# A change to a kernel

A Trainium2 kernel in raw Bass. Each change is traced through the code before it is run; then its result is given, and at the end why.

## The inputs

From the reference program:

~~~python
D_MODEL = 1024
BATCH = 1
SEQ = 1024
DEPTH = 1
HEAD_DIM = 64
DSA_HEADS = 8
IDX_HEADS = 8
IDX_DIM = 64
TOPK_MAX = 256
SWA_HEADS = 8
SWA_KV_HEADS = 2
WINDOW = 128
BLOCK = 128
MEM_TOKENS = 256
MEM_HEADS = 4
MEM_HEAD_DIM = D_MODEL // MEM_HEADS
D_MIX = (DSA_HEADS + SWA_HEADS) * HEAD_DIM
D_FF = 4 * D_MODEL
ROPE_THETA = 10000.0
LN_EPS = 1e-5
DEEPNORM_ALPHA = (2.0 * DEPTH) ** 0.25
DEEPNORM_BETA = (8.0 * DEPTH) ** -0.25
IN_SIZES = (DSA_HEADS * HEAD_DIM, HEAD_DIM, HEAD_DIM,
            IDX_HEADS * IDX_DIM, IDX_DIM, IDX_HEADS,
            SWA_HEADS * HEAD_DIM, SWA_KV_HEADS * HEAD_DIM, SWA_KV_HEADS * HEAD_DIM)
IN_COLS = sum(IN_SIZES)
kernel_name = "hymba_dsa_swa_sink_deepnorm_layer"
_drawn_inputs = setup_inputs
def setup_inputs(seed: int = 0) -> dict:
    key = jax.random.key(seed)
    ks = jax.random.split(key, 20)
    f32 = jnp.float32
    n = lambda k, shape, s: jax.random.normal(k, shape, f32) * s
    x = n(ks[0], (BATCH, SEQ, D_MODEL), 1.0)
    mem = n(ks[1], (BATCH, MEM_TOKENS, D_MODEL), 1.0)
    positions = jnp.broadcast_to(jnp.arange(SEQ, dtype=jnp.int32)[None, :], (BATCH, SEQ))
    return {
        "x": x,
        "mem": mem,
        "positions": positions,
        "w_in": n(ks[2], (DEPTH, D_MODEL, IN_COLS), D_MODEL ** -0.5),
        "b_in": n(ks[3], (DEPTH, IN_COLS), 0.01),
        "swa_sinks": n(ks[4], (DEPTH, SWA_HEADS), 0.5),
        "w_o": n(ks[5], (DEPTH, D_MIX, D_MODEL), D_MIX ** -0.5 * DEEPNORM_BETA),
        "ln1_g": 1.0 + n(ks[6], (DEPTH, D_MODEL), 0.02),
        "ln1_b": n(ks[7], (DEPTH, D_MODEL), 0.02),
        "wq_mem": n(ks[8], (DEPTH, D_MODEL, D_MODEL), D_MODEL ** -0.5),
        "wk_mem": n(ks[9], (DEPTH, D_MODEL, D_MODEL), D_MODEL ** -0.5),
        "wv_mem": n(ks[10], (DEPTH, D_MODEL, D_MODEL), D_MODEL ** -0.5),
        "wo_mem": n(ks[11], (DEPTH, D_MODEL, D_MODEL), D_MODEL ** -0.5 * DEEPNORM_BETA),
        "ln2_g": 1.0 + n(ks[12], (DEPTH, D_MODEL), 0.02),
        "ln2_b": n(ks[13], (DEPTH, D_MODEL), 0.02),
        "w_up": n(ks[14], (DEPTH, D_MODEL, D_FF), D_MODEL ** -0.5 * DEEPNORM_BETA),
        "w_down": n(ks[15], (DEPTH, D_FF, D_MODEL), D_FF ** -0.5 * DEEPNORM_BETA),
        "ln3_g": 1.0 + n(ks[16], (DEPTH, D_MODEL), 0.02),
        "ln3_b": n(ks[17], (DEPTH, D_MODEL), 0.02),
    }
def setup_inputs(seed=0):
    import zlib
    import numpy as np
    out = dict(_drawn_inputs(seed))
    spreads = {}
    factors = {'b_in': 8.0,
     'swa_sinks': 8.0,
     'ln1_g': 2.723,
     'ln1_b': 2.851,
     'ln2_g': 7.972,
     'ln2_b': 7.419,
     'ln3_g': 8.168,
     'ln3_b': 8.213}
    for name, (base, spread) in spreads.items():
        noise = np.random.default_rng([zlib.crc32(name.encode()), seed]).standard_normal(out[name].shape)
        drawn = base * np.exp(spread * noise) if base else spread * noise
        out[name] = __import__('jax').numpy.asarray(drawn.astype(out[name].dtype))
    for name, factor in factors.items():
        out[name] = (out[name] * factor).astype(out[name].dtype)
    return out
~~~

## The kernel

This version passes the check below. Parts that the changes do not touch are left out, as marked.

~~~python
import numpy as np
import concourse.bass as bass
from concourse import mybir
from concourse.alu_op_type import AluOpType as ALU
from contextlib import ExitStack
F32 = mybir.dt.float32
F32R = mybir.dt.float32r
I32 = mybir.dt.int32
U8 = mybir.dt.uint8
U16 = mybir.dt.uint16
BF16 = mybir.dt.bfloat16
ACT = mybir.ActivationFunctionType
AX = mybir.AxisListType
P = 128
# ... lines 15 to 17 left out
HEAD = 64
HEADS = 8
MEM = 256
MEM_HEADS = 4
MEM_HEAD = D // MEM_HEADS
TOPK = 256
NT = SEQ // P
NK = D // P
HALF = 512
ALPHA = 2.0 ** 0.25
LN_EPS = 1e-5
SCALE = HEAD ** -0.5
MEM_SCALE = MEM_HEAD ** -0.5
IDX_SCALE = (HEAD ** -0.5) * (HEADS ** -0.5)
MASKED = -1.0e30
FIRST_TOPK_TILE = TOPK // P
V_COLS = HEADS + HEAD + 2 * HEAD
# ... lines 35 to 61 left out
ROPE = rope_units()
N_HALVES = 2 * len(ROPE)
# ... lines 64 to 72 left out
ROT_IN_PSUM = range(max(INDEX_HALVES) // 2 + 1, len(ROPE) - 1)
ROT = HEAD // 2
# ... lines 75 to 80 left out
IDX = [(i, h) for i in INDEX_TILES for h in range(HEADS)]
def index_rows(v):
    if v not in INDEX_START:
        return range(0)
    return range(INDEX_START[v], INDEX_START[v] + HEADS)
def index_carried(v):
    return index_rows(v)[0:3] if v % 2 == 0 else range(0)
def index_own(v):
    return index_rows(v)[len(index_carried(v)):]
PAIR = 2
N_BAND = NT + FIRST_TOPK_TILE
BAND_HEADS = [(t, h) for t in range(N_BAND) for h in range(0, HEADS, PAIR)]
NS = len(BAND_HEADS)
PAIRS = HEADS // PAIR
DSA = [(i, h) for i in range(FIRST_TOPK_TILE, NT) for h in range(HEADS)]
ND = len(DSA)
BAND = 2 * P
def keys_of(t):
# ... lines 99 to 104 stand in the diff
A_MEM = A_ROPE + N_HALVES
A_ATT = A_MEM + 10 * MEM_HEADS
A_UP = A_ATT + NT - FIRST_TOPK_TILE
L_ATT = 0
L_GEMM = L_ATT + ND
L_DOWN = L_GEMM + 3 * 2 * NT
T_SWA = 0
T_DSA = []
_n = T_SWA + NS
for _i, _h in DSA:
    T_DSA.append(_n)
    _n += (_i + 4) // 4
T_O = _n
T_STAGE = T_O + 2 * NT
N_SEL = NT - FIRST_TOPK_TILE
WIDE = N_SEL - 3
EARLY = WIDE - 1
TOP_BIT = 30
# ... lines 123 to 145 left out
def product_steps():
    cost = [48, 48] + 4 * [12] + 4 * [12]
    total, at, steps = MEM_HEADS * sum(cost), 0, {}
    for use in range(10 * MEM_HEADS):
        pieces = (0, 1) if use % 10 < 2 else (None,)
        for piece in pieces:
            n = FIRST_PRODUCT + (NS - FIRST_PRODUCT) * at // total
# ... lines 153 to 160 left out
def last_uses():
    last = {}
    for r, (c, _, _) in enumerate(ROPE):
# ... lines 164 to 192 left out
def build_layer(nc, a):
    def place(name, shape, dtype, kb):
        return nc.alloc_sbuf_tensor_at(name, shape, dtype, offset=base + int(kb * 1024))
    base = (nc.sbuf_base + 63) // 64 * 64
    ctx = ExitStack()
    with ctx:
        def sem(name):
            return ctx.enter_context(nc.semaphore(name))
        def sems(name, n):
            return [sem(f"{name}{i}") for i in range(n)]
        raw = [place(f"raw{s}", [P, CHUNK], F32, 8 * s) for s in range(2)]
        w_at = [16, 32, 80, 96]
        w_hi = [place(f"w_hi{s}", [P, CHUNK], F32R, w_at[s]) for s in range(4)]
        w_lo = [place(f"w_lo{s}", [P, CHUNK], F32R, w_at[s] + 8) for s in range(4)]
        x_hi = place("x_hi", [P, NK, SEQ], F32R, 48)
        x_lo = place("x_lo", [P, NK, SEQ], F32R, 80)
        h_buf = place("h_buf", [P, NT, D], F32, 48)
        mem_hi = place("mem_hi", [P, NK, MEM], F32R, 80)
        mem_lo = place("mem_lo", [P, NK, MEM], F32R, 88)
        logit = [place(f"logit{s}", [P, SEQ], F32, 96 + 4 * s) for s in range(2)]
        prob_t = [place(f"prob_t{s}", [P, SEQ], F32, 104 + 4 * s) for s in range(2)]
        band_logit = [place(f"band_logit{s}", [P, PAIR * BAND], F32, 96 + 2 * s) for s in range(4)]
        band_prob_t = [place(f"band_prob_t{s}", [P, PAIR * BAND], F32, 104 + 2 * s) for s in range(4)]
        key_hi = [place(f"key_hi{j}", [P, SEQ], F32R, 112 + 8 * j) for j in range(4)]
        key_lo = [place(f"key_lo{j}", [P, SEQ], F32R, 116 + 8 * j) for j in range(4)]
        q_tile = [place(f"q_tile{s}", [P, HEADS, P], F32R, 144 + 4 * s) for s in range(3)]
        roped = [[place(f"roped{s}_{h}", [P, HALF], F32, (156, 191)[s] + 2 * h) for h in range(2)]
                 for s in range(2)]
        score, at = {}, 160.0
        for i in range(FIRST_TOPK_TILE, NT):
            score[i] = place(f"score{i}", [P, (i + 1) * P], F32, at)
            at += (i + 1) * P * 4 / 1024
        x_raw = [place(f"x_raw{k}", [P, SEQ], F32, (128 if k < 4 else 160) + 4 * (k % 4))
                 for k in range(NK)]
        pos_i = place("pos_i", [P, SEQ], I32, 144)
        angle = place("angle", [P, SEQ], F32, 112)
        turns = place("turns", [P, SEQ], F32, 116)
        b_v = place("b_v", [P, V_COLS], F32, 120)
        act_hi = place("act_hi", [P, NT, NK, P], F32R, 112)
        act_lo = place("act_lo", [P, NT, NK, P], F32R, 144)
# ... lines 233 to 238 stand in the diff
        mem_raw = place("mem_raw", [P, NK, MEM], F32, 120)
        kv_hi = [place(f"kv_hi{s}", [P, 2, MEM], F32R, 120 + 4 * s) for s in range(2)]
        kv_lo = [place(f"kv_lo{s}", [P, 2, MEM], F32R, 122 + 4 * s) for s in range(2)]
        stage_out = [place(f"stage_out{s}", [P, HALF], F32, 199 + 2 * s) for s in range(2)]
# ... lines 243 to 249 stand in the diff
        sign = place("sign", [P, N_SEL], F32, 204.125)
        trial = place("trial", [P, N_SEL], I32, 204.15625)
        plain = place("plain", [P, N_SEL], I32, 204.1875)
        refused = place("refused", [P, N_SEL], I32, 204.21875)
        negative = place("negative", [P, N_SEL], F32, 204.25)
        threshold = place("threshold", [P, N_SEL], F32, 204.28125)
        ties = place("ties", [P, N_SEL], F32, 204.3125)
        level = place("level", [P, N_SEL], F32, 204.34375)
        offset = place("offset", [P, N_SEL], F32, 204.375)
        unread_early = {c: place(f"unread_early{c}", [P, SEQ], BF16, 112 + 2 * m) for m, c in enumerate(EARLY_TILES)}
        unread_late = {c: place(f"unread_late{c}", [P, SEQ], BF16, 52 + 4 * m) for m, c in enumerate(WIDE_TILES)}
        unread = [[place(f"unread{e}_{s}", [P, SEQ], U8, (197, 156)[e] + s) for s in range(2)] for e in range(2)]
        is_tie = [place("is_tie", [P, 5 * P], U8, 159.25), unread[1][0]]
        tie_rank = place("tie_rank", [P, SEQ], U16, 158)
        p_store = place("p_store", [P, NT, HALF], F32, 176.5)
        gamma = place("gamma", [P, D], F32, 192.5)
        beta = place("beta", [P, D], F32, 196.5)
        x_res = [place(f"x_res{s}", [P, HALF], F32, 200.5 + 2 * s) for s in range(2)]
# ... lines 268 to 278 left out
        ident = place("ident", [P, P], F32, 204.5)
        swa_mask = place("swa_mask", [P, 2 * P], F32, 205.5)
        causal = place("causal", [P, 2 * P], F32, 206.5)
        bias_qk = place("bias_qk", [P, 14], F32, 207.5)
        sinks = place("sinks", [P, HEADS], F32, 207.5625)
        neg_sinks = place("neg_sinks", [P, HEADS], F32, 207.59375)
# ... lines 285 to 299 left out
        banks = ctx.enter_context(nc.psum_tensor("banks", [P, 8 * HALF], F32))
# ... lines 301 to 323 left out
        ring_s = [banks[:, (2 + s) * HALF:(3 + s) * HALF] for s in range(3)]
# ... lines 325 to 327 left out
        def attended(eng, tile):
            if tile < N_BAND:
                eng.wait_ge(swa_multiplied, PAIRS * (tile + 1))
            else:
                filled(eng, a_full, A_ATT + tile - N_BAND)
        def normalised(eng, tile):
            if tile < N_BAND:
                eng.wait_ge(swa_free, tile + 1)
            else:
                emptied(eng, a_free, A_ATT + tile - N_BAND)
# ... lines 338 to 360 left out
        mem_lo_done = sem("mem_lo_done")
        raw_in = sems("raw_in", 2)
        w_rounded = sem("w_rounded")
        v_w_rounded = sem("v_w_rounded")
        v_w_ready = sem("v_w_ready")
        w_ready = sem("w_ready")
        trig_steps = sem("trig_steps")
        trig_done = sem("trig_done")
        rope_done = sem("rope_done")
        relu_done = sem("relu_done")
        dve_step = sem("dve_step")
        kv_hi_done = sem("kv_hi_done")
        stored = sems("stored", 2)
        prob_done = sem("prob_done")
        pv_done = sem("pv_done")
        trial_ready = sem("trial_ready")
        wide_counted = sem("wide_counted")
        swa_scored = sem("swa_scored")
# ... lines 379 to 386 stand in the diff
        bn_done = sem("bn_done")
        std_done = sem("std_done")
        ln_done = sem("ln_done")
        mem_bias_done = sem("mem_bias_done")
        mem_prob_done = sem("mem_prob_done")
        sq_done = sem("sq_done")
        hid_hi_done = sem("hid_hi_done")
        hid_ready = sem("hid_ready")
        out_done = sem("out_done")
        half_down = sem("half_down")
        last_rstd_done = sem("last_rstd_done")
        last_scaled = sem("last_scaled")
        last_shifted = sem("last_shifted")
        raw_up_in = sem("raw_up_in")
        seven_step = sem("seven_step")
        seven_ready = sem("seven_ready")
        hidden_summed = sem("hidden_summed")
        hidden_rounded = sem("hidden_rounded")
# ... lines 405 to 410 left out
        CONSTS = [("ident", ident), ("swa_mask", swa_mask), ("causal", causal),
# ... lines 412 to 418 left out
        def v_piece(p):
            n = NK * V_COLS // PIECES
            return slice(p * n, (p + 1) * n)
# ... lines 422 to 425 left out
        def columns_of(c):
            return NK * V_COLS if c == C_V else CHUNK
# ... lines 428 to 446 left out
        def _(sp):
# ... lines 448 to 450 left out
            def load_queries(j):
# ... lines 452 to 454 left out
                else:
                    swa, i = j < NT - FIRST_TOPK_TILE + NT, (j - (NT - FIRST_TOPK_TILE)) % NT
                    row = HEAD_ROW["S" if swa else "D"]
                    units = N_ROPE_SWA if swa else len(ROPE)
                for s in range(2):
                    sp.wait_ge(qk_stored[s], 64 * (units // 2))
                if j >= 3:
# ... lines 462 to 464 left out
                    elif before < N_BAND:
                        sp.wait_ge(swa_scored, PAIRS * (before + 1))
                    else:
                        filled(sp, l_full, L_ATT + (before - N_BAND) * HEADS + HEADS - 1)
                for part in range(2):
                    for half in range(2):
                        d0 = part * HEAD + half * ROT
                        for m in range(2):
                            r0 = row + (2 * m + half) * P
                            sp.dma_start(q_tile[j % 3][d0:d0 + ROT, 4 * m:4 * m + 4, :].bitcast(F32),
                                         qk_dram[part, r0:r0 + P, i * P:(i + 1) * P]
# ... lines 476 to 479 left out
            def load_key(j, landed):
                for part, key in enumerate((key_hi[j], key_lo[j])):
                    for d0 in range(0, P, ROT):
                        r0 = d0 % HEAD // ROT * P + j * ROT
                        sp.dma_start(key[d0:d0 + ROT, :].bitcast(F32),
                                     qk_dram[part, r0:r0 + ROT, :]).then_inc(landed, 16)
# ... lines 486 to 496 left out
            sp.dma_start(sinks[:], a["sinks"].partition_broadcast(P)).then_inc(consts_in, 16)
# ... lines 498 to 574 left out
            for half in range(2):
                col = slice(half * HALF, (half + 1) * HALF)
# ... lines 577 to 580 left out
        def _(pool):
# ... lines 582 to 587 left out
            def split_weights(c, s, n, source):
                for p in range(PIECES):
                    col = slice(p * n // PIECES, (p + 1) * n // PIECES)
                    pool.tensor_scalar(w_hi[s][:, col], source[:, col], 1.0, 1.0, ALU.mult, ALU.mult)\
                        .then_inc(w_rounded, 1)
                for p in range(PIECES):
                    col = slice(p * n // PIECES, (p + 1) * n // PIECES)
# ... lines 595 to 610 left out
            def chain(ins):
                steps[0] += 1
                ins.then_inc(seven_step, 1)
                pool.wait_ge(seven_step, steps[0])
# ... lines 615 to 654 left out
            for t in range(4, NT - 1):
                pool.wait_ge(last_scaled, t - 3)
                for half in range(2):
                    col = slice(half * HALF, (half + 1) * HALF)
# ... lines 659 to 661 left out
        def _(pe):
# ... lines 663 to 672 left out
            for k in range(NK):
# ... lines 674 to 676 left out
                for t in range(NT):
                    tok = slice(t * P, (t + 1) * P)
                    mm = exact(v_bank[t][:, 0:V_COLS], [(x_hi[:, k, tok], x_lo[:, k, tok], wh[:, k, :], wl[:, k, :])],
# ... lines 680 to 682 left out
            def project(r, j):
                c, _, hf = ROPE[r]
# ... lines 685 to 690 left out
                col = slice(j * P, (j + 1) * P)
                tok = slice(hf * HALF, (hf + 1) * HALF)
# ... lines 693 to 705 left out
            def split_scores(dst, q, key, k0, width):
                for lo in range(0, width, HALF):
                    hi = min(lo + HALF, width)
                    pe.matmul(dst[:, lo:hi], q, key_hi[key][:, k0 + lo:k0 + hi], start=True, stop=False)
                    mm = pe.matmul(dst[:, lo:hi], q, key_lo[key][:, k0 + lo:k0 + hi], start=False, stop=True)
# ... lines 711 to 722 left out
            def memory_product(use, piece):
# ... lines 724 to 731 left out
                if what < 2:
                    wh, wl = parts_of(C_MEM + 4 * h + what, NK)
                    col = slice(piece * P, (piece + 1) * P)
# ... lines 735 to 739 left out
                elif what < 6:
                    emptied(pe, a_free, n)
                    wh, wl = parts_of(C_MEM + 4 * h + 2, 2)
                    for j in range(2):
                        col = slice((2 * (what - 2) + j) * P, (2 * (what - 2) + j + 1) * P)
# ... lines 745 to 747 left out
                else:
# ... lines 749 to 751 left out
                    row = slice(mt * P, (mt + 1) * P)
                    col = slice(half * HALF, (half + 1) * HALF)
                    mm = exact(dst[:], [(kv_hi[1][:, k, row], kv_lo[1][:, k, row], wh[:, k, col], wl[:, k, col])
                                        for k in range(2)])
                mm.then_inc(a_full[m % 2], 1)
            def swa_scores(g):
                t, h = BAND_HEADS[g]
                k0, nk = keys_of(t)
                key = 2 + h // (HEADS // 2) if t < NT else 0
                j = NT - FIRST_TOPK_TILE + t
                pe.wait_ge(q_in[j % 3], 128 * (j // 3 + 1))
                if g == 0:
                    pe.wait_ge(swa_keys_in, 16 * 16)
                    for n in range(len(IDX) - 3, len(IDX)):
                        indexed(pe, i_free, n)
                if t == NT and h == 0:
                    pe.wait_ge(dsa_keys_in, 16 * 8)
                if g >= 3:
                    pe.wait_ge(swa_masked, g - 2)
                for e in range(PAIR):
                    mm = split_scores(ring_s[g % 3][:, e * BAND:(e + 1) * BAND], q_tile[j % 3][:, h + e, :],
                                      key, k0 * P, nk * P)
# ... lines 774 to 786 stand in the diff
                k0, nk = keys_of(t)
# ... lines 788 to 799 stand in the diff
                nk = i + 1
                j = NT - FIRST_TOPK_TILE + NT + i
                pe.wait_ge(q_in[j % 3], 128 * (j // 3 + 1))
                m = L_ATT + d
                freed(pe, l_free, m)
                if d == 0:
                    pe.wait_ge(swa_masked, NS)
                if nk * P > HALF:
                    normalised(pe, N_BAND - 1)
                split_scores(ring_l[m % 2], q_tile[j % 3][:, h, :], 0, 0, nk * P).then_inc(l_full[m % 2], 1)
            def turn_probs(d):
                nk = DSA[d][0] + 1
                pe.wait_ge(prob_done, NS + d + 1)
                for g in range((nk + 3) // 4):
                    m = T_DSA[d] + g
                    freed(pe, t_free, m)
                    for j in range(4 * g, min(4 * g + 4, nk)):
                        mm = pe.transpose(ring_t[m % 2][:, (j % 4) * P:(j % 4 + 1) * P],
                                          prob[d % 2][:, j * P:(j + 1) * P], ident[:])
                    mm.then_inc(t_full[m % 2], 1)
            def times_values(d):
# ... lines 821 to 826 left out
                for j in range(i + 1):
                    mm = pe.matmul(ring_a[m % 2][:, h * HEAD:(h + 1) * HEAD], prob_t[d % 2][:, j * P:(j + 1) * P],
                                   v_all[:, j, HEADS:HEADS + HEAD], start=(j == 0), stop=(j == i))
                mm.then_inc(a_full[m % 2] if h == HEADS - 1 else pv_done, 1)
            def turn_tile(n, block_of):
                for g in range(2):
                    freed(pe, t_free, n + g)
                    for j in range(4):
                        mm = pe.transpose(ring_t[(n + g) % 2][:, j * P:(j + 1) * P],
                                          block_of(4 * g + j), ident[:])
                    mm.then_inc(t_full[(n + g) % 2], 1)
            def turn_o(t):
                normalised(pe, t)
                normalised(pe, NT + t)
# ... lines 841 to 868 left out
            def up(u, j):
# ... lines 870 to 877 left out
                col = slice(j * P, (j + 1) * P)
                tiles = slice(4 * hf, 4 * hf + 4)
# ... lines 880 to 885 left out
            def seventh(p, m):
# ... lines 887 to 893 left out
                for tt in range(4):
# ... lines 895 to 897 left out
                    tok = slice(tt * P, (tt + 1) * P)
# ... lines 899 to 901 left out
            def down_pair(u):
# ... lines 903 to 910 left out
                for tt in range(4):
                    n = L_DOWN + 4 * ((u - N_SINGLE) // 2) + tt
                    freed(pe, l_free, n)
                    tok = slice(tt * P, (tt + 1) * P)
                    for half in range(2):
                        col = slice(half * HALF, (half + 1) * HALF)
# ... lines 917 to 925 left out
            project_pairs(0, len(ROPE))
# ... lines 927 to 982 left out
        def _(act):
# ... lines 984 to 995 left out
            def round_roped(r, h):
                act.wait_ge(rope_done, 2 * r + h + 1)
# ... lines 998 to 1001 left out
            def store_roped(r, part, h):
                _, what, hf = ROPE[r]
                row = (BIAS_COLUMN[what] + h) * P
                tok = slice(hf * HALF, (hf + 1) * HALF)
                if part == 0:
# ... lines 1007 to 1011 left out
                act.dma_start(qk_dram[part, row:row + P, tok], src).then_inc(qk_stored[r % 2], 16)
# ... lines 1013 to 1024 left out
            def rectify_scores(n):
                width = (IDX[n][0] + 1) * P
                indexed(act, i_full, n)
                act.activation(ring_i[n % 3][:, 0:width], ring_i[n % 3][:, 0:width], ACT.Relu)\
# ... lines 1029 to 1047 left out
            for r in range(len(ROPE)):
# ... lines 1049 to 1057 left out
                if r < len(ROPE) - 1:
                    move_roped(r)
            def move_memory(use):
# ... lines 1061 to 1065 left out
                if use == 2:
                    for s in range(2):
                        act.wait_ge(qk_stored[s], 32 * len(ROPE))
                if what < 2:
                    if h:
                        filled(act, a_full, m - 10 + 4)
                    act.activation(kv_hi[what][:], ring_a[m % 2][:], ACT.Copy).then_inc(kv_hi_done, 1)
                    return
                e = 8 * h + what - 2
                if e >= 2:
                    act.wait_ge(stored[e % 2], 16 * (e // 2))
                act.activation(stage_out[e % 2][:], ring_a[m % 2][:], ACT.Copy).then_inc(a_free[m % 2], 1)
                emptied(act, a_free, m)
                if what < 6:
                    k = 2 * (what - 2)
                    dst = g_dram[k:k + 2, :, h * MEM:(h + 1) * MEM].rearrange("k p n -> p k n")
                    src = stage_out[e % 2][:].rearrange("p (k n) -> p k n", k=2)
                else:
                    mt, half = divmod(what - 6, 2)
                    dst = u_dram[2 * h + mt, :, half * HALF:(half + 1) * HALF]
                    src = stage_out[e % 2][:]
# ... lines 1087 to 1093 stand in the diff
                if g >= 4:
# ... lines 1095 to 1102 stand in the diff
                if g >= 4:
                    act.wait_ge(swa_multiplied, g - 3)
                m = T_SWA + g
                filled(act, t_full, m)
                w = PAIR * keys_of(BAND_HEADS[g][0])[1] * P
                act.activation(band_prob_t[g % 4][:, 0:w], ring_t[m % 2][:, 0:w], ACT.Copy)\
                    .then_inc(t_free[m % 2], 1)
            def exp_unit(d):
                i, h = DSA[d]
                width = (i + 1) * P
                col = slice((NT + i) * HEADS + h, (NT + i) * HEADS + h + 1)
                emptied(act, l_free, L_ATT + d)
                if d >= 2:
                    filled(act, t_full, T_DSA[d - 1] - 1)
                else:
                    for g in (NS - 4 + 2 * d, NS - 3 + 2 * d):
                        filled(act, t_full, T_SWA + g)
                act.activation(prob[d % 2][:, 0:width], logit[d % 2][:, 0:width], ACT.Exp, scale=-1.0,
                               bias=neg_max[:, col], accum_out=sums[:, col]).then_inc(prob_done, 1)
            def move_probs(d):
                nk = DSA[d][0] + 1
                if d >= 2:
                    multiplied(act, d - 2)
                else:
                    act.wait_ge(swa_multiplied, NS - 2 + 2 * d)
                for g in range((nk + 3) // 4):
                    m = T_DSA[d] + g
                    filled(act, t_full, m)
# ... lines 1131 to 1139 stand in the diff
                if n == 4:
# ... lines 1141 to 1148 stand in the diff
                    exp_unit(n - 1 - NS)
                for q in counts_at(n)[0:1]:
                    count_scores(q)
                for use in products_at(n)[0:1]:
                    move_memory(use)
                if 0 <= n - 3 < NS:
                    swa_move(n - 3)
                if 0 <= n - 2 - NS < ND:
                    move_probs(n - 2 - NS)
                for use in products_at(n)[1:2]:
                    move_memory(use)
                for q in counts_at(n)[1:]:
                    count_scores(q)
            def round_groups(n, t):
                for g in range(2):
                    filled(act, t_full, n + g)
                    act.activation(act_hi[:, t, 4 * g:4 * g + 4, :], ring_t[(n + g) % 2][:], ACT.Copy)\
                        .then_inc(hi_done, 1)
# ... lines 1167 to 1176 left out
            normalised(act, 2 * NT - 1)
# ... lines 1178 to 1181 left out
            for g in range(N_GEMM):
                stage, ch, t = g // (2 * NT), g // NT % 2, g % NT
                if stage == 1:
# ... lines 1185 to 1189 left out
                    for hh in range(2):
                        col = slice(hh * MEM, (hh + 1) * MEM)
                        e = act.activation(dst[:, col], ring_l[n % 2][:, col], ACT.Exp, scale=MEM_SCALE,
# ... lines 1193 to 1277 left out
            for t in range(4, NT):
                root(2 * NT + t)
                if t < NT - 1:
                    act.wait_ge(last_rstd_done, t - 3)
                    act.activation(h_buf[:, t, :], h_buf[:, t, :], ACT.Copy, scale=last_rstd[t % 2][:])\
                        .then_inc(last_scaled, 1)
        @block.vector
        def _(dve):
            steps = [0]
            def chain(ins):
                steps[0] += 1
                ins.then_inc(dve_step, 1)
                dve.wait_ge(dve_step, steps[0])
            def then(ins):
                steps[0] += 1
                ins.then_inc(dve_step, 1)
# ... lines 1294 to 1314 left out
            for part in (PI_A, PI_B):
                chain(dve.scalar_tensor_tensor(out=angle[:], in0=turns[:], scalar=-part, in1=angle[:],
# ... lines 1317 to 1328 left out
            for t in range(NT):
                dve.wait_ge(v_full, t + 1)
                dve.tensor_tensor(v_all[:, t, :], v_bank[t][:, 0:V_COLS], b_v[:], ALU.add).then_inc(v_done, 1)
            chain(dve.tensor_scalar(neg_sinks[:], sinks[:], -1.0, None, ALU.mult))
            dve.wait_ge(v_done, NT)
            chain(dve.tensor_scalar(v_all[:, :, 0:HEADS], v_all[:, :, 0:HEADS], IDX_SCALE, None, ALU.mult))
            def rope_first(r):
                n, s = A_ROPE + 2 * r, r % 2
                what, hf = ROPE[r][1:]
                tok = slice(hf * HALF, (hf + 1) * HALF)
# ... lines 1339 to 1349 left out
            def rope_second(r):
                n, s = A_ROPE + 2 * r + 1, r % 2
                what, hf = ROPE[r][1:]
                tok = slice(hf * HALF, (hf + 1) * HALF)
# ... lines 1354 to 1357 left out
                if r:
                    dve.wait_ge(rope_done, 2 * r)
                c1 = then(dve.scalar_tensor_tensor(out=turned, in0=src, scalar=b, in1=sin[:, tok],
                                                   op0=ALU.add, op1=ALU.mult))
                dve.wait_ge(dve_step, c1)
                emptied(dve, a_free, n - 1)
                dve.tensor_tensor(roped[s][0][:], roped[s][0][:], turned, ALU.subtract)\
                    .then_inc(rope_done, 1)
                dve.wait_ge(rope_done, 2 * r + 1)
# ... lines 1367 to 1369 left out
                dve.tensor_tensor(roped[s][1][:], roped[s][1][:], turned, ALU.add).then_inc(rope_done, 1)
# ... lines 1371 to 1375 left out
            def rotate_and_split(v):
# ... lines 1377 to 1384 left out
                for part in range(2):
                    for n in carried[part:part + 1]:
                        index_sum(n)
                    if r < POOL_SPLIT:
                        split_roped(r, part)
                for n in carried[2:]:
                    index_sum(n)
            def index_sum(n):
                i, h = IDX[n]
                width = (i + 1) * P
                dve.wait_ge(relu_done, n + 1)
                src, w = ring_i[n % 3][:, 0:width], v_all[:, i, h:h + 1]
# ... lines 1397 to 1402 left out
                if h == HEADS - 1:
                    indexed(dve, i_free, n)
                    own = slice(i * P, width)
                    chain(dve.tensor_tensor(score[i][:, own], score[i][:, own], causal[:, P:2 * P], ALU.add))
# ... lines 1407 to 1409 left out
            def set_next(c, k):
                col = slice(c, c + 1)
# ... lines 1412 to 1419 left out
            wide = slice(EARLY, N_SEL)
            def tally(c, compare, limit, start):
# ... lines 1422 to 1424 left out
                width = (i + 1) * P
                dst = unread[place_now[0]][len(written) % 2][:, 0:width]
                written.append(then(dve.tensor_scalar(dst, score[i][:], limit, start, compare, ALU.add,
                                                      accum_out=count[:, c:c + 1])))
                return 0.19 + width / 937.0
            def prepare(c):
                i, col = FIRST_TOPK_TILE + c, slice(c, c + 1)
                width = (i + 1) * P
# ... lines 1433 to 1436 left out
                ranked = then(dve.tensor_scalar(minus_rank[:, col], negative[:, col],
                                                float(2 * TOPK - 1 - width), -float(TOPK), ALU.mult, ALU.add))
# ... lines 1439 to 1446 left out
                offsets = then(dve.tensor_scalar(offset[:, col], minus_rank[:, col], -2.0, -float(width),
# ... lines 1448 to 1451 left out
            def select_keys():
# ... lines 1453 to 1476 left out
                def finish(c):
                    i = FIRST_TOPK_TILE + c
                    width = (i + 1) * P
                    col = slice(c, c + 1)
                    limit, rank, tie = threshold[:, col], tie_rank[:, 0:width], is_tie[c >= WIDE][:, 0:width]
                    chain(dve.tensor_scalar(score[i][:], score[i][:], sign[:, col], None, ALU.mult))
                    yield width / 1700.0, None
# ... lines 1484 to 1488 left out
                    yield width / 1700.0, None
                    chain(dve.tensor_tensor_scan(rank, tie, tie, 0.0, ALU.add, ALU.bypass))
                    yield width / 900.0, None
                    chain(dve.scalar_tensor_tensor(out=tie, in0=rank, scalar=ties[:, col], in1=tie,
                                                   op0=ALU.is_gt, op1=ALU.mult))
                    yield width / 900.0, None
                    chain(dve.scalar_tensor_tensor(out=score[i][:], in0=score[i][:], scalar=limit, in1=tie,
                                                   op0=ALU.is_lt, op1=ALU.max))
                    yield width / 900.0, None
                    chain(dve.tensor_scalar(score[i][:], score[i][:], MASKED, None, ALU.mult))
                    yield width / 1700.0, i
# ... lines 1500 to 1541 left out
            selected = set(range(FIRST_TOPK_TILE))
            def select_for(us):
                while us > 0 and len(selected) < NT:
                    cost, tile = next(selection, (1e9, None))
                    us -= cost
                    if tile is not None:
                        selected.add(tile)
                    if pending:
                        pending.pop(0)()
            def flush(left=0):
                while len(pending) > left:
                    pending.pop(0)()
            def select_until(i):
                while i not in selected:
                    tile = next(selection)[1]
                    if tile is not None:
                        selected.add(tile)
            def split_mem():
# ... lines 1560 to 1565 stand in the diff
                place_now[0] = 1
            def split_memory(use):
                h, kv = divmod(use, 10)
                if kv < 2:
                    m = A_MEM + use
                    dve.wait_ge(kv_hi_done, 2 * h + kv + 1)
                    dve.tensor_tensor(kv_lo[kv][:], ring_a[m % 2][:], kv_hi[kv][:].bitcast(F32),
                                      ALU.subtract).then_inc(a_free[m % 2], 1)
# ... lines 1574 to 1590 stand in the diff
                i, h = DSA[d]
                select_until(i)
                width = (i + 1) * P
                col = slice((NT + i) * HEADS + h, (NT + i) * HEADS + h + 1)
                m = L_ATT + d
                filled(dve, l_full, m)
                if d >= 2:
                    dve.wait_ge(prob_done, NS + d - 1)
                else:
                    dve.wait_ge(prob_done, NS - 2 + 2 * d)
# ... lines 1601 to 1612 stand in the diff
                    dve.wait_ge(prob_done, PAIRS * (tile + 1))
                else:
                    m = A_ATT + tile - N_BAND
                    src, free = ring_a[m % 2][:], a_free[m % 2]
                    dve.wait_ge(prob_done, NS + (tile - N_BAND + 1) * HEADS)
# ... lines 1618 to 1626 stand in the diff
                dve.tensor_tensor(h_buf[:, tile % NT, col:col + HEADS * HEAD]
                                  .rearrange("p (h d) -> p h d", h=HEADS),
                                  src.rearrange("p (h d) -> p h d", h=HEADS),
                                  inv_sum[:].rearrange("p (h o) -> p h o", o=1)
                                  .to_broadcast([P, HEADS, HEAD]), ALU.mult).then_inc(free, 1)
            last_half = N_HALVES - 1
            for v in range(last_half):
                if v - 1 in INDEX_HALVES:
                    prepare(INDEX_HALVES[v - 1] - FIRST_TOPK_TILE)
                if v >= BESIDE_HALF:
                    set_all(counts_beside_rope(v))
                    if v % 2:
                        flush(2)
                        select_for(NARROW_EARLY)
                        flush()
                    else:
                        select_for(NARROW_EARLY)
                        flush(2)
                rotate_and_split(v)
                flush()
            split_mem()
            set_all(counts_beside_rope(last_half))
# ... lines 1649 to 1659 stand in the diff
                if n < NS:
                    swa_mask_logits(n)
                elif n < NS + ND:
                    mask_logits(n - NS)
                for use in products_at(n - 1):
                    split_memory(use)
                set_all(counts_at(n - 1))
                if n >= 2:
                    select_for(BUDGET_BAND if n < NS else BUDGET_DSA)
                    flush()
            def low_groups(n, t, count):
                for g in range(2):
                    dve.wait_ge(hi_done, count + g + 1)
                    dve.tensor_tensor(act_lo[:, t, 4 * g:4 * g + 4, :], ring_t[(n + g) % 2][:],
                                      act_hi[:, t, 4 * g:4 * g + 4, :].bitcast(F32), ALU.subtract)\
                        .then_inc(t_free[(n + g) % 2], 1)
            def moments(n, t):
                for half in range(2):
# ... lines 1678 to 1680 left out
            def norm(n, t):
# ... lines 1682 to 1684 left out
                c1 = then(dve.tensor_scalar(var_eps[:], mean_var[n % 2][:, 1:2], LN_EPS, None, ALU.add))
# ... lines 1686 to 1691 left out
                dve.wait_ge(dve_step, max(c1, c2))
# ... lines 1693 to 1710 left out
            for g in range(N_GEMM + 2):
                stage, ch, t = g // (2 * NT), g // NT % 2, g % NT
                n = L_GEMM + g
                col = slice(ch * HALF, (ch + 1) * HALF)
# ... lines 1715 to 1778 left out
            def add_seventh(p, m, tiles=range(4)):
                x = number(p, m)
                for tt in tiles:
                    g = 4 * x + tt
                    dve.wait_ge(seven_full, g + 1)
                    for hf, ch, way in RESULT[m]:
                        out = h_buf[:, 4 * hf + tt, ch * HALF:(ch + 1) * HALF]
                        y = last_writer(x, hf, ch)
                        if y is None:
                            dve.wait_ge(ln_done, NT + 4 * hf + tt + 1)
                            ins = dve.scalar_tensor_tensor(out=out, in0=out, scalar=ALPHA, in1=ring_m[g % 6][:],
                                                           op0=ALU.mult, op1=ALU.add if way > 0 else ALU.subtract)
                        else:
                            dve.wait_ge(seven_added, 4 * y + tt + 1)
                            ins = dve.tensor_tensor(out, out, ring_m[g % 6][:], ALU.add if way > 0 else ALU.subtract)
                    ins.then_inc(seven_added, 1)
# ... lines 1795 to 1870 left out
            def add_half(t, half):
                n, col = L_DOWN + t, slice(half * HALF, (half + 1) * HALF)
# ... lines 1873 to 1876 left out
                ins = dve.tensor_tensor(h_buf[:, t, col], h_buf[:, t, col], ring_l[n % 2][:, col], ALU.add)
                if half == 0:
                    dve.wait_ge(dve_step, then(ins))
                else:
                    ins.then_inc(l_free[n % 2], 1)
                    emptied(dve, l_free, n)
                return then(dve.bn_stats(bn[t % 2][:, half, :], h_buf[:, t, col]))
            def last_norm(t):
# ... lines 1885 to 1888 left out
                c1 = then(dve.tensor_scalar(var_eps[:], mean_var[s][:, 1:2], LN_EPS, None, ALU.add))
# ... lines 1890 to 1894 left out
                dve.wait_ge(dve_step, max(c1, c2))
# ... lines 1896 to 1904 left out
                for half in range(2):
                    col = slice(half * HALF, (half + 1) * HALF)
# ... lines 1907 to 1917 left out
INPUTS = ("x", "x_t", "mem_t", "positions", "w_v", "w_k", "w_iq", "w_dq", "w_sq", "bias_qk", "bias_v", "sinks",
          "wk_mem", "wv_mem", "wq_mem", "wo_mem", "w_o", "w_up", "w_down", "gamma", "beta",
          "ident", "swa_mask", "causal", "inv_freq")
def k_tiles(w):
    return np.ascontiguousarray(w.reshape(-1, P, w.shape[1]).transpose(1, 0, 2))
def lay_out(x, mem, positions, w_in, b_in, swa_sinks, w_o, ln1_g, ln1_b, wq_mem, wk_mem, wv_mem, wo_mem,
# ... lines 1924 to 1929 left out
    at = np.cumsum([0, HEADS * HEAD, HEAD, HEAD, HEADS * HEAD, HEAD, HEADS, HEADS * HEAD, 2 * HEAD, 2 * HEAD])
    w, b = w_in[0], b_in[0]
    names = ("dq", "dk", "dv", "iq", "ik", "iw", "sq", "sk", "sv")
    part = {n: (w[:, at[i]:at[i + 1]], b[at[i]:at[i + 1]]) for i, n in enumerate(names)}
    g["w_v"] = k_tiles(np.concatenate([part[n][0] for n in ("iw", "dv", "sv")], axis=1)).reshape(P, -1)
    g["bias_v"] = np.concatenate([part[n][1] for n in ("iw", "dv", "sv")])
    paired = lambda z: z.reshape(*z.shape[:-1], -1, 2, ROT).swapaxes(-3, -2).reshape(z.shape)
    keys = lambda j: paired(np.concatenate([part[n][j] for n in ("dk", "ik", "sk")], axis=-1))
    g["w_k"] = k_tiles(keys(0)).reshape(P, -1)
    for n in ("iq", "dq", "sq"):
        g[f"w_{n}"] = np.stack([k_tiles(paired(part[n][0][:, c:c + 256])).reshape(P, -1) for c in (0, 256)])
    g["bias_qk"] = np.concatenate([keys(1)] + [paired(part[n][1][c:c + 256]) for n in ("iq", "dq", "sq")
                                               for c in (0, 256)]).reshape(14, P).T
    g["sinks"] = swa_sinks[0]
# ... lines 1944 to 1955 left out
    g["ident"] = np.eye(P, dtype=np.float32)
    q, k = np.arange(P)[:, None], np.arange(P)[None, :]
    own = np.where(k <= q, 0.0, MASKED)
    g["swa_mask"] = np.concatenate([np.where(k > q, 0.0, MASKED), own], axis=1).astype(np.float32)
    g["causal"] = np.concatenate([np.zeros((P, P)), own], axis=1).astype(np.float32)
    inv = (10000.0 ** (-np.arange(0, HEAD, 2, dtype=np.float64) / HEAD)).astype(np.float32)
    g["inv_freq"] = np.tile(inv, P // (HEAD // 2)).reshape(P, 1)
# ... lines 1963 to 1976 left out
~~~

## The check

Each version is built for the chip and then run in the instruction-level simulator with its race detector on. The run must end, and the outputs must be finite and agree with the reference within bounds. A version can fail by a data race, a semaphore race, a deadlock, NaN or inf, wrong values, a read of memory that it has not written, or a refusal by the build. The simulator fills memory that was never written with NaN and refuses most reads of bytes that still belong to an earlier tile.

## Change 1, to the kernel above

~~~diff
--- before.py
+++ after.py
@@ -99,6 +99,10 @@
     if t >= NT:
         return 0, t - NT + 1
     return (t - 1, 2) if t else (0, 1)
+def first_key_column(t):
+    return P if t == 0 else 0
+def sink_column(t):
+    return P - 1 if t == 0 else 0
 def tile_at(n):
     return n // PAIRS if n < NS else N_BAND + (n - NS) // HEADS
 A_ROPE = 0
@@ -233,6 +237,8 @@
         v_all = place("v_all", [P, NT, V_COLS], F32, 176.5)
         cos = place("cos", [P, SEQ], F32, 183)
         sin = place("sin", [P, SEQ], F32, 187)
+        v_before = place("v_before", [P, NT - 1, 2 * HEAD], F32, 183)
+        sink_columns = place("sink_columns", [P, HEADS, BAND], F32, 96)
         rot_part = place("rot_part", [P, HALF], F32, 195)
         prob = [place(f"prob{s}", [P, SEQ], F32, 183 + 4 * s) for s in range(2)]
         band_prob = [place(f"band_prob{s}", [P, PAIR * BAND], F32, 64 + 4 * s) for s in range(4)]
@@ -243,7 +249,7 @@
         q_hi = [place(f"q_hi{s}", [P, HALF], F32R, 199 + 2 * s) for s in range(2)]
         neg_max = place("neg_max", [P, 2 * NT * HEADS], F32, 203)
         sums = place("sums", [P, 2 * NT * HEADS], F32, 203.5)
-        sink_exp = place("sink_exp", [P, HEADS], F32, 204)
+        not_first = place("not_first", [P, 1], F32, 204)
         inv_sum = place("inv_sum", [P, HEADS], F32, 204.03125)
         count = place("count", [P, N_SEL], F32, 204.0625)
         minus_rank = place("minus_rank", [P, N_SEL], F32, 204.09375)
@@ -379,8 +385,7 @@
         swa_masked = sem("swa_masked")
         swa_multiplied = sem("swa_multiplied")
         swa_free = sem("swa_free")
-        sink_sum = sem("sink_sum")
-        sink_done = sem("sink_done")
+        v_before_done = sem("v_before_done")
         hi_done = sem("hi_done")
         x_res_in = sems("x_res_in", 2)
         gb_in = sem("gb_in")
@@ -774,13 +779,15 @@
                 mm.then_inc(swa_scored, 1)
             def swa_turn(g):
                 nk = keys_of(BAND_HEADS[g][0])[1]
+                c0 = first_key_column(BAND_HEADS[g][0])
                 pe.wait_ge(prob_done, g + 1)
                 m = T_SWA + g
                 freed(pe, t_free, m)
                 for b in range(PAIR * nk):
                     e, j = divmod(b, nk)
                     mm = pe.transpose(ring_t[m % 2][:, b * P:(b + 1) * P],
-                                      band_prob[g % 4][:, e * BAND + j * P:e * BAND + (j + 1) * P], ident[:])
+                                      band_prob[g % 4][:, c0 + e * BAND + j * P:c0 + e * BAND + (j + 1) * P],
+                                      ident[:])
                 mm.then_inc(t_full[m % 2], 1)
             def swa_values(g):
                 t, h = BAND_HEADS[g]
@@ -788,12 +795,16 @@
                 if h == 0 and t:
                     normalised(pe, t - 1)
                 emptied(pe, t_free, T_SWA + g)
-                v0 = HEADS + HEAD + HEAD * (h // (HEADS // 2)) if t < NT else HEADS
+                kv = HEAD * (h // (HEADS // 2))
+                v0 = HEADS + HEAD + kv if t < NT else HEADS
+                if g == PAIRS:
+                    pe.wait_ge(v_before_done, 1)
                 for b in range(PAIR * nk):
                     e, j = divmod(b, nk)
+                    v = v_before[:, t - 1, kv:kv + HEAD] if 0 < t < NT and j == 0 else v_all[:, k0 + j, v0:v0 + HEAD]
                     mm = pe.matmul(swa_out[:, (h + e) * HEAD:(h + e + 1) * HEAD],
                                    band_prob_t[g % 4][:, b * P:(b + 1) * P],
-                                   v_all[:, k0 + j, v0:v0 + HEAD], start=(j == 0), stop=(j == nk - 1))
+                                   v, start=(j == 0), stop=(j == nk - 1))
                 mm.then_inc(swa_multiplied, 1)
             def scores(d):
                 i, h = DSA[d]
@@ -1087,7 +1098,8 @@
                 act.dma_start(dst, src).then_inc(stored[e % 2], 16)
             def swa_exp(g):
                 i, h = BAND_HEADS[g]
-                width = keys_of(i)[1] * P
+                c0 = sink_column(i) if i < NT else 0
+                c1 = first_key_column(i) + keys_of(i)[1] * P
                 act.wait_ge(swa_masked, g + 1)
                 if g == 0:
                     chunk_used(act, C_MEM - 1)
@@ -1095,8 +1107,8 @@
                     filled(act, t_full, T_SWA + g - 4)
                 for e in range(PAIR):
                     col = slice(i * HEADS + h + e, i * HEADS + h + e + 1)
-                    ex = act.activation(band_prob[g % 4][:, e * BAND:e * BAND + width],
-                                        band_logit[g % 4][:, e * BAND:e * BAND + width], ACT.Exp, scale=-1.0,
+                    part = slice(e * BAND + c0, e * BAND + c1)
+                    ex = act.activation(band_prob[g % 4][:, part], band_logit[g % 4][:, part], ACT.Exp, scale=-1.0,
                                         bias=neg_max[:, col], accum_out=sums[:, col])
                 ex.then_inc(prob_done, 1)
             def swa_move(g):
@@ -1131,9 +1143,6 @@
                     w = min(4, nk - 4 * g) * P
                     act.activation(prob_t[d % 2][:, g * HALF:g * HALF + w], ring_t[m % 2][:, 0:w],
                                    ACT.Copy).then_inc(t_free[m % 2], 1)
-            def exp_sinks(tile):
-                act.wait_ge(sink_sum, tile + 1)
-                act.activation(sink_exp[:], sink_exp[:], ACT.Exp).then_inc(sink_done, 1)
             for n in range(NS + ND + 3):
                 if n == 2:
                     move_roped(len(ROPE) - 1)
@@ -1141,8 +1150,6 @@
                     store_low(len(ROPE) - 1)
                 for use in products_at(n - 1)[2:]:
                     move_memory(use)
-                if n >= PAIRS and n % PAIRS == 1 and n // PAIRS <= NT:
-                    exp_sinks(n // PAIRS - 1)
                 if 0 <= n - 1 < NS:
                     swa_exp(n - 1)
                 elif 0 <= n - 1 - NS < ND:
@@ -1560,6 +1567,11 @@
                 dve.wait_ge(mem_hi_done, 1)
                 dve.tensor_tensor(mem_lo[:], mem_raw[:], mem_hi[:].bitcast(F32), ALU.subtract)\
                     .then_inc(mem_lo_done, 1)
+            def values_before():
+                chain(dve.tensor_scalar(not_first[:], ident[:, 0:1], -1.0, 1.0, ALU.mult, ALU.add))
+                dve.wait_ge(rope_done, 2 * len(ROPE))
+                dve.tensor_scalar(v_before[:], v_all[:, 0:NT - 1, HEADS + HEAD:V_COLS], not_first[:], None, ALU.mult)\
+                    .then_inc(v_before_done, 1)
             def move_place():
                 dve.wait_ge(qk_stored[0], 32 * len(ROPE))
                 dve.wait_ge(dve_step, steps[0])
@@ -1574,17 +1586,23 @@
             def swa_mask_logits(g):
                 i, h = BAND_HEADS[g]
                 width = keys_of(i)[1] * P
-                mask = (swa_mask if i < NT else causal)[:, BAND - width:]
+                mask = (swa_mask if i < NT else causal)[:, BAND - width + (1 if 0 < i < NT else 0):]
                 dve.wait_ge(swa_scored, g + 1)
                 if g == 0:
                     chunk_used(dve, C_MEM - 1)
+                    for t in range(2):
+                        column = sink_column(t)
+                        chain(dve.tensor_copy(sink_columns[:, :, column:column + 1],
+                                              neg_sinks[:].rearrange("p (h o) -> p h o", o=1)))
                 if g >= 4:
                     dve.wait_ge(prob_done, g - 3)
+                sink = 1 if 0 < i < NT else 0
                 for e in range(PAIR):
                     col = slice(i * HEADS + h + e, i * HEADS + h + e + 1)
-                    part = slice(e * BAND, e * BAND + width)
+                    part = slice(e * BAND + first_key_column(i) + sink, e * BAND + first_key_column(i) + width)
+                    scored = slice(e * BAND + sink, e * BAND + width)
                     start = neg_sinks[:, h + e:h + e + 1] if i < NT else 3.0e38
-                    ins = dve.tensor_tensor_reduce(band_logit[g % 4][:, part], ring_s[g % 3][:, part], mask,
+                    ins = dve.tensor_tensor_reduce(band_logit[g % 4][:, part], ring_s[g % 3][:, scored], mask,
                                                    -SCALE, start, ALU.add, ALU.min, neg_max[:, col])
                 ins.then_inc(swa_masked, 1)
             def mask_logits(d):
@@ -1601,12 +1619,6 @@
                 dve.tensor_tensor_reduce(logit[d % 2][:, 0:width], ring_l[m % 2][:, 0:width], score[i][:],
                                          -SCALE, 3.0e38, ALU.add, ALU.min, neg_max[:, col])\
                     .then_inc(l_free[m % 2], 1)
-            def add_sinks(tile):
-                dve.wait_ge(swa_masked, PAIRS * (tile + 1))
-                if tile:
-                    normalised(dve, tile - 1)
-                dve.tensor_tensor(sink_exp[:], neg_max[:, tile * HEADS:(tile + 1) * HEADS], sinks[:],
-                                  ALU.add).then_inc(sink_sum, 1)
             def normalise(tile):
                 if tile < N_BAND:
                     src, free = swa_out, swa_free
@@ -1618,9 +1630,6 @@
                 total = sums[:, tile * HEADS:(tile + 1) * HEADS]
                 if tile:
                     normalised(dve, tile - 1)
-                if tile < NT:
-                    dve.wait_ge(sink_done, tile + 1)
-                    chain(dve.tensor_tensor(total, total, sink_exp[:], ALU.add))
                 chain(dve.reciprocal(inv_sum[:], total))
                 attended(dve, tile)
                 col = HEADS * HEAD if tile < NT else 0
@@ -1649,11 +1658,10 @@
             for n in range(NS + ND + 4):
                 if n == 2:
                     rotate_and_split(last_half)
+                    values_before()
                     move_place()
                 if n >= 2 * PAIRS and n % PAIRS == 0 and n // PAIRS <= N_BAND + 1:
                     normalise(n // PAIRS - 2)
-                if n >= PAIRS and n % PAIRS == 0 and n // PAIRS <= NT:
-                    add_sinks(n // PAIRS - 1)
                 last = n - 4 - NS
                 if last >= 0 and last % HEADS == HEADS - 1:
                     normalise(N_BAND + last // HEADS)
~~~

### Trace

1. The hunks in order.
- `first_key_column(t)` gives 128 for tile 0, else 0. `sink_column(t)` gives 127 for tile 0, else 0.
- `v_before` takes 7·128·4 = 3584 bytes at 183 KiB. `sink_columns` takes 8·256·4 = 8 KiB at 96.
- `not_first` replaces `sink_exp` at 204. `v_before_done` replaces `sink_sum` and `sink_done`.
- `swa_turn` offsets its reads by c0. `swa_values` reads `v_before` for block 0 of tiles 1 to 7 and waits at g == 4.
- `swa_exp` covers c0 to c1. `exp_sinks` and its call go.
- `values_before` is added at n == 2. `swa_mask_logits` writes the sink columns at g == 0 and shifts its slices.
- `add_sinks`, its call, and the sink wait and add in `normalise` go.

2. Do the sink columns land where `band_logit` is read? `band_logit{s}` sits at 96 + 2s with 512 floats, so `e * BAND` is 1 KiB. `sink_columns[:, hd, c]` sits at 96 KiB + hd·1 KiB + 4c. PAIRS is 4, so g % 4 = h/2, and head h+e lies at slot h/2, half e, which is 96 + h + e KiB. The two addresses agree for every g.

3. Tile 0 (g = 0..3). Mask is `swa_mask[:, 128:]`, 128 wide. `part` is e·256+128 to e·256+256 and `scored` is e·256 to e·256+128, both 128 wide. `swa_exp` reads e·256+127 to e·256+256. Column 127 was filled by the copy at g == 0, so no unwritten byte is read. The sum takes 129 terms. `swa_turn` reads from 128 + e·256, and its largest end is 512, which is exactly the width of `band_prob`.

4. Tile 1 (g = 4..7) and tile 7 (g = 28..31). Mask is `swa_mask[:, 1:]`, 255 wide; `part` and `scored` both run from e·256+1 to e·256+256. Is column 0 still the sink? Tile 0 wrote only 128..255, and tiles 1 to 7 write only 1..255, so it is. Column 127 is overwritten by tile 1, after `dve.wait_ge(prob_done, g - 3)` shows that ACT has finished with that slot.

5. Does dropping key column 0 lose a key? The mask's first half is `np.where(k > q, 0.0, MASKED)`; for k = 0 no q satisfies it, so that column was always masked. Nothing is lost, and the minimum is unchanged because it starts from `neg_sinks`.

6. Is the sign right? `band_logit` holds -SCALE times the masked score, and `neg_max` is the minimum of that and -sink. Exp with scale -1 and bias `neg_max` on a stored -sink gives exp(sink - max). That is the term `add_sinks` and `exp_sinks` formerly computed from `neg_max + sinks`. `accum_out` adds it once per head.

7. Tiles 8 and 9 (g = 32..39) use the causal mask. `first_key_column` is 0 and sink is 0, giving widths 128 and 256 from column 0. `swa_exp` has c0 = 0 and c1 = 128 or 256. The old sink column is overwritten before it is read, as tile 8 writes column 0. These tiles take `v_all` at HEADS, since `0 < t < NT` is false.

8. The product. For t in 1..7 and j = 0, transposed row 0 holds the sink probability. `not_first` is 1 - ident[:, 0], which is 0 on partition 0 and 1 elsewhere, so row 0 of `v_before` is 0 and the sink adds nothing. `v_before[:, t - 1]` is block k0 = t - 1, columns kv to kv+64 of the slice starting at HEADS+HEAD, equal to the former v0. For j = 1, `v_all[:, t]` is read. At tile 0 the 127 column is excluded by c0 = 128.

9. Who writes at 183 first? `cos` occupies 183 to 187. `values_before` comes after `rotate_and_split(last_half)`, and waits `rope_done` for 2·len(ROPE). `rope_second` shows two increments per unit, the final one at the last add, so this total is met without later work. The cos reads are in left-out lines of these functions; their products feed the adds that increment `rope_done`. `v_all` spans 176.5 to 182.75 and `sin` starts at 187, so neither touches 183 to 186.5.

10. Is `v_before` overwritten too early by `prob[0]`, also at 183? ACT's first write is `exp_unit(0)` at n = 41. Before it, at n = 40, `swa_move(37)` waits `swa_multiplied` for 34. The last reader of `v_before` is g = 31, which makes the count 32. The DVE write is ordered through PE's `v_before_done` wait, so both hazards are closed.

11. Can the wait at g == 4 hang? DVE issues `values_before` at n = 2, before masking g = 2. PE's values for g = 4 need the mask of g = 4, later still on DVE. No new cycle appears. PE waits once, and its later reads follow in program order. Tile 0 never reads `v_before`.

12. Same-engine hazards on DVE. The VectorE page of the Trainium skill warns that a back-to-back read after write can be stale without a semaphore. `not_first` is written under `chain`, then read as a scalar. Both sink copies are chained, before `swa_masked` is raised. `neg_sinks` was chained at setup. `ident` arrives with the constants; DVE's wait on them is in left-out lines, so that point rests on unseen code. `sinks`, in the same group, was already read by DVE.

13. Does the copy at g == 0 write slots 1 to 3 too soon? It touches 96 to 104 KiB, all inside `w_hi[3]` and the end of `x_lo`. `chunk_used(dve, C_MEM - 1)` stands before it, a guard those slots had for g = 1..3 as well. `mem_lo` ends at 96, so it is clear.

14. Removed waits. `normalise` still waits `prob_done` for PAIRS·(tile+1), which orders its read of `sums`, and `normalised(dve, tile - 1)` protects `inv_sum`. No printed user of `sink_sum`, `sink_done` or `sink_exp` remains.

15. Operands. The copy has [P, 8, 1] on both sides. `v_before` and the `v_all` slice are both [P, 7, 128]. The reduce still has one PSUM input. Every matmul stays F32 against F32, with 64 output columns. Start and stop flags are unchanged.

16. Weighing. No fault was found. The riskiest access is `v_before` over `cos` and under `prob[0]`, closed by `dve.wait_ge(rope_done, 2 * len(ROPE))` on one side and by `act.wait_ge(swa_multiplied, g - 3)` on the other. What remains uncertain is the hidden constants wait for `ident`, and unseen users of 183 KiB. The forecast is a pass.

Verdict before the run: it passes the check (chance of passing: 90 in 100).

### Result

The version read memory that it had not written, or went out of bounds.

~~~text
RuntimeError: Attempt to read data for sbuf tensor band_logit0_68 (id: 25) accessed memory that's potentially conflicting with
  - sink_columns_115 (line 199, 
~~~

## Trying a fix

The message, cut after "line 199", says that a read through `band_logit0` met bytes that belong to `sink_columns`; 199 falls on the return line of `place`, where tensors are allocated. The only printed reader of `band_logit` is `swa_exp`. For g = 0, e = 0 it reads columns 127 to 255. `swa_mask_logits` writes columns 128 to 255 through `band_logit[0]`, but column 127, byte 508 past 96 KiB, was written through `sink_columns[:, 0, 127]`. The addresses agree, as step 2 holds, but the bytes belong to the other tensor. The added `tensor_copy` set this off. Column 0 of tiles 1 to 7, and slots 1 to 3, have the same slip. The repair must write every sink through the tensor that reads it. Doing so at the copy keeps placement, order and reads unchanged; `v_before` is written and read under one name.

~~~diff
--- before.py
+++ after.py
@@ -239,5 +239,4 @@
         sin = place("sin", [P, SEQ], F32, 187)
         v_before = place("v_before", [P, NT - 1, 2 * HEAD], F32, 183)
-        sink_columns = place("sink_columns", [P, HEADS, BAND], F32, 96)
         rot_part = place("rot_part", [P, HALF], F32, 195)
         prob = [place(f"prob{s}", [P, SEQ], F32, 183 + 4 * s) for s in range(2)]
@@ -1592,7 +1591,8 @@
                     chunk_used(dve, C_MEM - 1)
                     for t in range(2):
-                        column = sink_column(t)
-                        chain(dve.tensor_copy(sink_columns[:, :, column:column + 1],
-                                              neg_sinks[:].rearrange("p (h o) -> p h o", o=1)))
+                        for head in range(HEADS):
+                            column = head % PAIR * BAND + sink_column(t)
+                            chain(dve.tensor_copy(band_logit[head // PAIR][:, column:column + 1],
+                                                  neg_sinks[:, head:head + 1]))
                 if g >= 4:
                     dve.wait_ge(prob_done, g - 3)
~~~

Sixteen copies write columns 127 and 0 of both halves of all four slots under the name `swa_exp` reads. Head h + e goes to slot h / 2, half e, and each copy is chained before the first `swa_masked` increment, so order is as before. No space is added. The remaining risk is a fault the stopped run had not reached: `v_before` over `cos`, its later overwrite by `prob[0]`, or a left-out user of 183 KiB. The printed waits cover these, so a pass is likely. Chance of passing: 87 in 100.

The patched version passed the check.

The run confirms that writing each sink through `band_logit` ends the refusal; the patched version was not run on a chip. It quiets the check: the same values reach the same bytes. Two wide copies become sixteen chained one-column copies. The forecast's "The printed waits cover these" is false for "a left-out user of 183 KiB", which printed lines cannot settle, nor can they show the `cos` reads. No other place needs mending.

## Why change 1 failed

The rule comes from the stated check: most reads are refused when their bytes still belong to an earlier tile, even where the addresses agree and a semaphore orders the write before the read. Before the change `swa_exp` read only columns that the reduce had just written under the same name, so no mixed ownership arose.

The printed code already orders the right bytes for a chip: the copies are chained, `swa_masked` follows them and `swa_exp` waits on it. Only the checker objects. No chip run is shown.

The trace in hindsight. Step 2 found that the two addresses agree and took this as settling the access. Step 3 then concluded "Column 127 was filled by the copy at g == 0, so no unwritten byte is read", asking whether the bytes had been written but not under which name. The printed lines showed it: `sink_columns` and the four `band_logit` tensors are separate allocations over 96 to 104 KiB, and the check refuses most reads of bytes of another tile. Step 4 has the same gap for column 0 of tiles 1 to 7.

Step 13 places 96 to 104 KiB at "the end of `x_lo`"; `x_lo` is 32 KiB from 80, so it runs to 112 and this range is inside it. Step 16 named `v_before` as riskiest. That access is unchanged in the patched version, which passes; the aliased sink column was the risk.

To carry over. When a change writes part of a buffer through a second allocation that overlaps it, check each later read for bytes last written under the other name. Equal addresses and a correct semaphore order do not satisfy this simulator; writing through the allocation that is read did here.
